# A change to a kernel

A Trainium2 kernel in raw Bass. Each change is traced through the code before it is run; then its result is given, and at the end why.

## The inputs

From the reference program:

~~~python
D_MODEL = 2048
BATCH = 1
SEQ = 512
DEPTH = 1
DEC_BATCH = 8
DEC_SEQ = 1
PAST_LEN = 256
PAGE_SIZE = 128
HEAD_DIM = 64
N_HEADS = 16
D_ATTN = N_HEADS * HEAD_DIM
D_CONV = D_MODEL - D_ATTN
CONV_W = 3
DIL_STEPS = 128
DILATIONS = (1, 4, 16)
WINDOWS = tuple(DIL_STEPS * d for d in DILATIONS)
W_MAX = max(WINDOWS)
N_BUCKETS = 32
MAX_EXACT = N_BUCKETS // 2
MAX_DIST = W_MAX
D_FF = ((8 * D_MODEL + 2) // 3 + 255) // 256 * 256
D_PLE = 256
EPS = 1e-6
SPLITS = [D_ATTN, 2 * D_ATTN, 3 * D_ATTN, 3 * D_ATTN + D_CONV, 3 * D_ATTN + 2 * D_CONV]
D_IN = 3 * D_ATTN + 3 * D_CONV
kernel_name = "hymba_dilated_swa_shortconv_step"
_drawn_inputs = setup_inputs
def setup_inputs(seed: int = 0) -> dict:
    key = jax.random.key(seed)
    ks = jax.random.split(key, 24)
    f32 = jnp.float32
    nrm = lambda k, shape, s=1.0: jax.random.normal(k, shape, f32) * s
    gain = lambda k, shape: 1.0 + 0.05 * jax.random.normal(k, shape, f32)
    L_buf = min(W_MAX, PAST_LEN)
    return {
        "x_prompt": nrm(ks[0], (BATCH, SEQ, D_MODEL)),
        "x_sample": nrm(ks[1], (DEC_BATCH, DEC_SEQ, D_MODEL)),
        "p_prompt": nrm(ks[2], (DEPTH, BATCH, SEQ, D_PLE)),
        "p_sample": nrm(ks[3], (DEPTH, DEC_BATCH, DEC_SEQ, D_PLE)),
        "cache_k": nrm(ks[4], (DEPTH, DEC_BATCH, L_buf, N_HEADS, HEAD_DIM)),
        "cache_v": nrm(ks[5], (DEPTH, DEC_BATCH, L_buf, N_HEADS, HEAD_DIM)),
        "state_conv": nrm(ks[6], (DEPTH, DEC_BATCH, CONV_W - 1, D_CONV)),
        "rel_bias": nrm(ks[7], (N_BUCKETS, N_HEADS), 0.5),
        "g_mix": gain(ks[8], (DEPTH, D_MODEL)),
        "w_in": nrm(ks[9], (DEPTH, D_MODEL, D_IN), D_MODEL ** -0.5),
        "q_norm": gain(ks[10], (DEPTH, HEAD_DIM)),
        "k_norm": gain(ks[11], (DEPTH, HEAD_DIM)),
        "conv_w": nrm(ks[12], (DEPTH, CONV_W, D_CONV), CONV_W ** -0.5),
        "g_attn_out": gain(ks[13], (DEPTH, D_ATTN)),
        "g_conv_out": gain(ks[14], (DEPTH, D_CONV)),
        "w_out": nrm(ks[15], (DEPTH, D_ATTN + D_CONV, D_MODEL), (D_ATTN + D_CONV) ** -0.5),
        "g_ffn": gain(ks[16], (DEPTH, D_MODEL)),
        "w_gate": nrm(ks[17], (DEPTH, D_MODEL, D_FF), D_MODEL ** -0.5),
        "w_up": nrm(ks[18], (DEPTH, D_MODEL, D_FF), D_MODEL ** -0.5),
        "w_down": nrm(ks[19], (DEPTH, D_FF, D_MODEL), D_FF ** -0.5),
        "g_ple": gain(ks[20], (DEPTH, D_MODEL)),
        "w_ple_gate": nrm(ks[21], (DEPTH, D_MODEL, D_MODEL), D_MODEL ** -0.5),
        "w_ple_proj": nrm(ks[22], (DEPTH, D_PLE, D_MODEL), D_PLE ** -0.5),
    }
def setup_inputs(seed=0):
    import zlib
    import numpy as np
    out = dict(_drawn_inputs(seed))
    spreads = {}
    factors = {'g_ple': 21.502}
    for name, (base, spread) in spreads.items():
        noise = np.random.default_rng([zlib.crc32(name.encode()), seed]).standard_normal(out[name].shape)
        drawn = base * np.exp(spread * noise) if base else spread * noise
        out[name] = __import__('jax').numpy.asarray(drawn.astype(out[name].dtype))
    for name, factor in factors.items():
        out[name] = (out[name] * factor).astype(out[name].dtype)
    return out
~~~

## The kernel

This version passes the check below. Parts that the changes do not touch are left out, as marked.

~~~python
from contextlib import ExitStack
import numpy as np
import concourse.bass as bass
from concourse import mybir
F32 = mybir.dt.float32
F32R = mybir.dt.float32r
ALU = mybir.AluOpType
ACT = mybir.ActivationFunctionType
X = mybir.AxisListType.X
P = 128
D_MODEL, SEQ, DEC, PAST = 2048, 512, 8, 256
HEADS, HD = 16, 64
# ... lines 13 to 19 left out
T = SEQ + DEC
HALF = T // 2
KT = D_MODEL // P
KA = D_ATTN // P
KC = D_CONV // P
QB = SEQ // P
# ... lines 26 to 38 left out
ROW_W = PAST + 1
# ... lines 40 to 75 left out
def bucket_table():
    dist = SEQ - 1 - np.arange(BIAS_W)
# ... lines 78 to 99 left out
def build(nc, cache_k, cache_v, state_conv, rel_bias, w_in, w_out, w_down, w_ple_gate, w_gate, w_up,
# ... lines 101 to 103 left out
    skew_dram = nc.dram_tensor("skew_dram", (HEADS, P, SEQ), F32, kind="Internal").ap()
    row_dram = nc.dram_tensor("row_dram", (KA, DEC, 2, ROW_W), F32, kind="Internal").ap()
    p_dram = nc.dram_tensor("p_dram", (KA, DEC, 2, ROW_W), F32, kind="Internal").ap()
    h_dram = nc.dram_tensor("h_dram", (P, KT, T), F32, kind="Internal").ap()
    f_dram = nc.dram_tensor("f_dram", (P, FT, 2, T), F32, kind="Internal").ap()
# ... lines 109 to 119 left out
    rstd = sb("rstd", [P, T])
    gsq = sb("gsq", [P, T])
    tmp = sb("tmp", [P, 4, T])
    headsum = sb("headsum", [P, P])
    half_mask = sb("half_mask", [P, 2])
    state_t = sb("state_t", [P, KC, 2 * DEC])
    odd_minus = sb("odd_minus", [P, KP2])
    row = tmp[0:2 * DEC, 3, 0:ROW_W]
# ... lines 128 to 131 left out
    slots_a = sb("slots_a", [P, KT // 2, 2, T], F32R, lower)
    hid = sb("hid", [P, KT, T], scope=lower)
    mixers = ExitStack()
    sums = sb("sums", [P, 2, T], scope=mixers)
    first_slots = ExitStack()
    slots_c = sb("slots_c", [P, KT // 2, 2, T], F32R, first_slots)
# ... lines 138 to 140 left out
    v_t = sb("v_t", [P, T], scope=mix)
    k_t = sb("k_t", [P, T], scope=mix)
    q_t = sb("q_t", [P, T], scope=mix)
    k_hi2 = sb("k_hi2", [P, 2, SEQ], F32R, mix)
    k_lo2 = sb("k_lo2", [P, 2, SEQ], F32R, mix)
    q_both1 = sb("q_both1", [P, SEQ], F32R, mix)
    v_both = sb("v_both", [P, QB, 2, P], F32R, mix)
    u_t = sb("u_t", [P, 2 + T], scope=mix)
    p_rows = sb("p_rows", [P, DEC, ROW_W], scope=mix)
    skew = p_rows.rearrange("p b i -> p (b i)")[:, 0:2 * SEQ].rearrange("p (e s) -> p e s", e=2)
    prob = sb("prob", [P, 2, SEQ], scope=mix)
# ... lines 152 to 154 left out
    cached = sb("cached", [P, DEC, ROW_W], scope=mix)
    kv = cached.rearrange("p b i -> p (b i)")[:, 0:DEC * PAST].rearrange("p (n f) -> p n f", f=P)
    qkv_s = sb("qkv_s", [P, 3, DEC], scope=mix)
    kq_s = sb("kq_s", [P, DEC], scope=mix)
    kq_pair = sb("kq_pair", [P, DEC, 2], scope=mix)
    key_sc = sb("key_sc", [P, KCACHE, 2 * DEC], scope=mix)
    row_bias = sb("row_bias", [2 * DEC, ROW_W], scope=mix)
    row_stats = sb("row_stats", [2 * DEC, 3], scope=mix)
    mix.close()
    start = ExitStack()
    sb("below_x", [P, 3, T], scope=start)
# ... lines 166 to 179 left out
    slots_b = sb("slots_b", [P, 21, 2, T], F32R, down)
# ... lines 181 to 186 left out
    sig_t = sb("sig_t", [P, 2, T], scope=upper)
    up_t = sb("up_t", [P, 2, T], scope=upper)
    upper.close()
    early = ExitStack()
    sb("below_q", [P, KT + KA - 1, T], scope=early)
    q_both = (sb("q_both0", [P, SEQ], F32R, early), q_both1)
    early.close()
    after = ExitStack()
    proj = sb("proj", [P, KT, T], scope=after)
# ... lines 196 to 199 left out
    def o_low(final):
        return (v_t if final else gate_t)[:, 0:SEQ]
# ... lines 202 to 253 left out
    s_unit = sem("unit_multiplied")
    s_read = sem("product_read")
# ... lines 256 to 262 left out
    d_bias, d_skew, d_rows = sem("bias_stored"), sem("skew_stored"), sem("row_bias_stored")
# ... lines 264 to 274 left out
    s_rden, s_prob, s_pt, s_pthi, s_pt2, s_pv, s_o = (sem("row_sum_inverted"), sem("probabilities"),
# ... lines 276 to 278 left out
    s_qb, s_mul, s_key, s_str, s_row, s_sexp, s_out = (
        sem("q_spread"), sem("keys_times_q"), sem("key_scores"), sem("samples_transposed"),
        sem("row_step"), sem("row_exponentials"), sem("sample_step"))
    d_p, l_p_rows = sem("sample_probs_stored"), sem("sample_probs_landed")
# ... lines 283 to 313 left out
    def _(sp):
# ... lines 315 to 320 left out
        def load_x(g):
            sp.dma_start(hid[:, g * XP:(g + 1) * XP, :], x_tiles[:, g * XP:(g + 1) * XP, :]).then_inc(l_x[g], 16)
# ... lines 323 to 366 left out
        sp.wait_ge(s_o, 2 * KA)
        sp.wait_ge(s_out, 3 * KA)
# ... lines 369 to 416 left out
        sp.dma_start(y_tiles[:, KT - 1, :], hid[:, KT - 1, :]).then_inc(d_last, 16)
    @block.tensor
    def _(pe):
        mm = nc.tensor.matmul
        def unit(at, u, operand, tiles, slot, first, last, ready=None, between=None, n0=0, signal=True, to=None):
            pe.wait_ge(s_wlo, at.count(u))
            to = acc_of(slot) if to is None else to
# ... lines 424 to 444 left out
        def column_sums(tile):
            for b in range(QB):
                mm(aux[:, BANK_D, b:b + 1], tile[:, b * P:(b + 1) * P], ones[:, 0:1], start=True, stop=True)
            return mm(aux[0:DEC, BANK_D, QB:QB + 1], tile[:, SEQ:T], ones[:, 0:1], start=True, stop=True)
# ... lines 449 to 452 left out
        def attention(a, g, final=False):
            if g in (3, 5, 7, 9):
# ... lines 455 to 458 left out
                if pair_of == 2:
                    pe.wait_ge(s_o, 2 * a + 1)
# ... lines 461 to 477 left out
                done.then_inc(s_pt, 1)
            if g <= 7:
                e, qb = g // QB, g % QB
                if g == 0:
                    pe.wait_ge(s_root, 2 * a + 2)
                    pe.wait_ge(s_qk2, 2 * a + 2)
                    pe.wait_ge(s_khi2, a + 1)
                else:
                    pe.wait_ge(s_biased, 8 * a + g)
                out, q = aux[:, BANK_S, 0:(qb + 1) * P], q_both[e][:, qb * P:(qb + 1) * P]
                mm(out, q, k_hi2[:, e, 0:(qb + 1) * P], start=True, stop=False)
                done = mm(out, q, k_lo2[:, e, 0:(qb + 1) * P], start=False, stop=True)
                done.then_inc(s_score, 1)
            if g in (1, 2):
                if g == 1:
                    pe.wait_ge(s_cols, 3 * a + 3)
                if g == 2:
                    pe.wait_ge(s_mul, 2 * a + 1)
                for b in range(4):
                    n = 4 * (g - 1) + b
                    done = nc.tensor.transpose(aux[:, BANK_D, b * P:(b + 1) * P],
                                               qkv_s[:, 0, n:n + 1].broadcast_to([P, P]), ident[:, :])
                done.then_inc(s_qb, 1)
            if g == 5:
                pe.wait_ge(s_key, 4 * a + 4)
                for t in range(KCACHE):
                    nc.tensor.transpose(aux[0:2 * DEC, BANK_D, t * P:(t + 1) * P], key_sc[:, t, :], ident[:, :])
                mm(aux[0:2 * DEC, BANK_D, PAST:PAST + 1], kq_pair[:, :, :], ones[:, 0:1],
                   start=True, stop=True).then_inc(s_str, 1)
        def heads(j, a, g):
            if g == 8:
                if a is not None:
                    pe.wait_ge(s_biased, 8 * a + 8)
# ... lines 511 to 519 left out
            if g == 10:
                if a is not None:
# ... lines 522 to 528 left out
        def pair(at, j, a):
            for g in range(PAIR_UNITS):
                n = g // 2
                if g % 2 == 0 and (a is not None or n >= 2):
                    pe.wait_ge(s_read, 6 * j + (n - 1))
                unit(at, g, mixed, range(g % 2 * KU, (g % 2 + 1) * KU), n % 2, g % 2 == 0, g % 2 == 1,
                     (s_x, g * KU + 1) if a is None and g < 2 else None)
                if a is None and g == 5:
# ... lines 537 to 539 left out
                if a is None and g == 6:
# ... lines 541 to 544 left out
                    nc.tensor.transpose(aux[:, BANK_D, 0:DEC], gsq[0:DEC, QB:QB + 1].broadcast_to([DEC, P]),
                                        ident[0:DEC, 0:DEC]).then_inc(s_xspread, 1)
                if a is not None:
# ... lines 548 to 571 left out
        nc.tensor.transpose(aux[:, BANK_D, 0:DEC], gsq[0:DEC, QB:QB + 1].broadcast_to([DEC, P]),
                            ident[0:DEC, 0:DEC]).then_inc(s_wide, 1)
        for i in range(2, KT):
            if i == 2:
                pe.wait_ge(s_v2, KA)
                pe.wait_ge(s_o, 2 * (KA - 1))
# ... lines 578 to 582 left out
            if 3 <= i <= PAIR_UNITS + 2:
                attention(KA - 1, i - 3, final=True)
# ... lines 585 to 629 left out
        def gate_up(at, it, r, fresh=False):
            first = fresh and r == 0
# ... lines 632 to 652 left out
        for r in range(TURN):
            gate_up(Span(U_G), 0, r, fresh=True)
# ... lines 655 to 711 left out
    def _(act):
        on = nc.scalar.activation
        def split(at, u, width=UNIT):
# ... lines 715 to 717 left out
            on(whi[:, u % HILO, 0:width], wraw[:, u % RAW, 0:width], ACT.Copy).then_inc(s_whi, 1)
        def root_of(tile, width):
            return on(halves(tile[:, :]), aux_sum, ACT.Sqrt, bias=EPS, scale=1.0 / width)
        def attention(a, g, final=False):
            if 1 <= g <= 8:
# ... lines 723 to 727 left out
                on(pthi[:, 0:c % QB + 1, c % 2, :], aux[:, BANK_T, 0:w].rearrange("p (k f) -> p k f", f=P), ACT.Copy
                   ).then_inc(s_pthi, 1)
            if g in (5, 9):
                e = (g - 5) // 4
                if e == 0:
                    if final:
                        act.wait_ge(d_v, 16 * KA)
                    else:
                        act.wait_ge(s_conv, a + 1)
                act.wait_ge(s_pv, 4 * a + 2 * (e + 1))
                on(o_low(final)[e * HD:(e + 1) * HD, :], aux[(1 - e) * HD:(2 - e) * HD, BANK_O, :], ACT.Copy).then_inc(s_olow, 1)
            if g <= 7:
                w = (g % QB + 1) * P
                act.wait_ge(s_nmax, 8 * a + (g + 1))
                on(prob[:, g % 2, 0:w], prob[:, g % 2, 0:w], ACT.Exp, bias=stats[:, 0:1],
                   accum_out=stats[:, 1:2]).then_inc(s_exp, 1)
            if g == 5:
# ... lines 745 to 750 stand in the diff
            on(q_both[1][HD:P, :], q_t[HD:P, 0:SEQ], ACT.Copy).then_inc(s_qkhi, 1)
        def heads(j, a, g, last):
            if g == 7:
                if a is not None:
                    act.wait_ge(s_ssq, 2 * j)
                act.wait_ge(s_read, 6 * j + 3)
                if a is None:
                    act.wait_ge(s_vkq, 3)
                on(sq[:, :], k_t[:, :], ACT.Square).then_inc(s_sq, 1)
            if g == 8:
                act.wait_ge(s_ssq, 2 * j + 1)
                if a is not None:
# ... lines 763 to 766 left out
                on(sq[:, :], q_t[:, :], ACT.Square).then_inc(s_sq, 1)
                act.wait_ge(s_qk, 2 * j + 1)
                if a is not None:
                    act.wait_ge(s_score, 8 * a + 8)
                for e in range(2):
                    rows = slice(e * HD, (e + 1) * HD)
                    done = on(k_hi2[rows, e, :], k_t[rows, 0:SEQ], ACT.Copy)
                done.then_inc(s_qkhi, 1)
                for e in range(2):
                    rows = slice((1 - e) * HD, (2 - e) * HD)
                    done = on(k_hi2[rows, e, :], k_t[e * HD:(e + 1) * HD, 0:SEQ], ACT.Copy)
# ... lines 778 to 781 left out
            if g == 10:
                act.wait_ge(s_nat, j + 1)
                if a is not None:
                    act.wait_ge(s_pv, 4 * a + 4)
                    act.wait_ge(s_v2, j)
                for e in range(2):
                    own = slice(e * HD, (e + 1) * HD)
                    done = on(v_both[:, :, e, own], aux[:, BANK_T, :].rearrange("p (b f) -> p b f", b=QB)[:, :, own],
                              ACT.Copy)
# ... lines 791 to 793 left out
        def pair(at, j, a, last=False):
            for g in range(PAIR_UNITS):
                split(at, g + HILO)
                if a is None and g < 4:
                    for t in X_SQUARES[g]:
                        square_x(t)
                if a is None and g == 5:
                    act.wait_ge(s_nsum, N_X)
                    on(gsq[:, 0:QB], aux[:, BANK_D, 0:QB], ACT.Sqrt, bias=EPS, scale=1.0 / D_MODEL)
                    on(gsq[0:DEC, QB:QB + 1], aux[0:DEC, BANK_D, QB:QB + 1], ACT.Sqrt, bias=EPS, scale=1.0 / D_MODEL
                       ).then_inc(s_nroot, 1)
                if a is not None:
                    attention(a, g)
                heads(j, a, g, last)
                if last and g == 10:
                    act.wait_ge(s_unit, U_CONV - 1)
                    for c in range(KC - 1):
                        act.wait_ge(s_conv, c + 1)
                        conv_hi(c)
        def conv_hi(c):
            operand_hi(c, hid[:, KA + c, :], ROWS["conv"] + c).then_inc(s_xhi, 1)
        def operand_hi(m, source, gain):
            return on(mixed(m)[:, 0, :], source, ACT.Copy, scale=cols[:, gain:gain + 1])
        act.dma_start(cols[:, :], gains).then_inc(l_gains, 16)
        for g in range(1, PIECES, 2):
            act.dma_start(hid[:, g * XP:(g + 1) * XP, :], x_tiles[:, g * XP:(g + 1) * XP, :]).then_inc(l_x[g], 16)
        act.dma_start(state_t[:, :, :], old_state).then_inc(l_state, 16)
        act.wait_ge(l_gains, 16)
        for t in range(KT):
            if t % XP == 0:
                act.wait_ge(l_x[t // XP], 16)
            operand_hi(t, hid[:, t, :], ROWS["mix"] + t).then_inc(s_xhi, 1)
            if t == 4:
                act.wait_ge(s_table, 1)
                on(bias_sb.rearrange("h (a w) -> h a w", a=2), aux[0:HEADS, BANK_S:BANK_D + 1, 0:BIAS_W // 2], ACT.Copy
# ... lines 829 to 833 left out
        def square_x(t):
            if t > 2:
                act.wait_ge(s_xadd, t - 2)
            on(x_sum if t == 0 else tmp[:, t % 2, :], hid[:, t, :], ACT.Square).then_inc(s_xsq, 1)
# ... lines 838 to 840 left out
        pair(Span((KA - 1) * PAIR_UNITS), KA - 1, KA - 2, last=True)
        at = Span(U_CONV)
        act.wait_ge(s_conv, KC)
        conv_hi(KC - 1)
        for i in range(KT):
            if i == 0:
                act.wait_ge(s_nsum, N_CONV)
                on(gsq[:, 0:QB], aux[:, BANK_D, 0:QB], ACT.Sqrt, bias=EPS, scale=1.0 / D_CONV)
                on(gsq[0:DEC, QB:QB + 1], aux[0:DEC, BANK_D, QB:QB + 1], ACT.Sqrt, bias=EPS, scale=1.0 / D_CONV
                   ).then_inc(s_nroot, 1)
            split(at, i + HILO)
            if 3 <= i <= PAIR_UNITS + 2:
                attention(KA - 1, i - 3, final=True)
            if i < KA - 1:
                operand_hi(KC + i, hid[:, i, :], ROWS["attn"] + i).then_inc(s_xhi, 1)
            if i == 1:
                q_hi(KA - 1)
            if i == 13:
                act.wait_ge(s_o, 2 * KA)
                act.wait_ge(s_out, 3 * KA)
                operand_hi(KT - 1, hid[:, KA - 1, :], ROWS["attn"] + KA - 1).then_inc(s_xhi, 1)
            if i == KT - 1:
                act.wait_ge(s_nsum, N_ATTN)
                root_of(rstd_attn, D_ATTN).then_inc(s_nroot, 1)
        def block_hi(at, it, r, v):
            w = 7 * r + v
# ... lines 867 to 880 left out
            on(whi[:, w % HILO, :], source, ACT.Copy).then_inc(s_whi, 1)
        def half_scaled(p):
# ... lines 883 to 886 left out
            on(b12[:, p % 2, :], hid[:, 2 * p, HALF:T], ACT.Copy, scale=cols[:, g0:g0 + 1]).then_inc(s_b12, 1)
        def even_top_hi(p):
            g0 = ROWS["ffn"] + 2 * p
            return on(part_hi(p, 0, 1).squeeze(1), hid[:, 2 * p, 0:HALF], ACT.Copy, scale=cols[:, g0:g0 + 1])
        def odd_hi(p):
            g1 = ROWS["ffn"] + 2 * p + 1
            return on(part_hi(p, 1, 3), halves(hid[:, 2 * p + 1, :]), ACT.Copy, scale=cols[:, g1:g1 + 1])
        def sums_hi(p):
            act.wait_ge(s_parts, 4 * p + 4)
            for first, last, source in sum_groups(p):
                done = on(part_hi(p, first, last), source, ACT.Copy)
            done.then_inc(s_xphi, 1)
        def square_h(i):
# ... lines 900 to 902 left out
            on(acc_h if i == 0 else gsq[:, :], hid[:, i, :], ACT.Square).then_inc(s_hsq, 1)
# ... lines 904 to 930 left out
        def gate_up(at, it, r, fresh=False, last=False):
            i = it * 2 + r // 2
            gate_set = tmp[:, r // 2 * 2:r // 2 * 2 + 2, :]
            first = fresh and r == 0
            for u in range(7):
                w = 7 * r + u
                act.wait_ge(s_unit, at.count(w))
                if u == 0:
# ... lines 939 to 941 left out
                    on(q1_t, bank(Z_), ACT.Copy).then_inc(s_cp, 1)
                if u == 2:
                    if r % 2 == 0:
                        if not fresh:
                            act.wait_ge(d_flo[r // 2], it * 16)
                        to = gate_set[:, 0, 0:HALF]
                    else:
                        if not (fresh and r == 1):
                            act.wait_ge(s_f, i * 3 - 1)
                        to = up_t[:, 0, 0:HALF]
                    on(to, first_to(2) if first else bank(Z_), ACT.Copy).then_inc(s_cp, 1)
# ... lines 953 to 963 left out
                if r % 2 == 1 and u == 0:
                    act.wait_ge(s_sc, it * 4 + r)
                    if fresh and r == 1:
# ... lines 967 to 970 left out
                    on(sig_t[:, :, :], gate_set, ACT.Sigmoid).then_inc(s_sig, 1)
                if r % 2 == 0 and u == 1 and not first:
                    hidden_hi(it * 2 + r // 2 - 1, tmp[:, (r // 2 + 1) % 2 * 2:(r // 2 + 1) % 2 * 2 + 2, :])
        def hidden_hi(i, source):
            act.wait_ge(s_f, i * 3 + 2)
            on(sig_t[:, :, :].bitcast(F32R), source, ACT.Copy).then_inc(s_fhi, 1)
        for r in range(TURN):
            gate_up(Span(U_G), 0, r, fresh=True)
# ... lines 979 to 985 left out
        def first_copy(i, b):
            m = i * 4 + b
            act.wait_ge(s_unit, m + (U_D + 1))
            on(halves(hid[:, m, :]), first_down(b), ACT.Copy).then_inc(s_read, 1)
# ... lines 990 to 1000 left out
        for c in range(1, CHUNKS):
            if c == CHUNKS - 1:
                act.wait_ge(l_p, 16)
                act.wait_ge(s_unit, U_CHUNK[c])
                for t in range(KP):
                    on(p_slot(t)[:, 0, :], p_t[:, t, :], ACT.Copy).then_inc(s_phi, 1)
            with act.Fori(0, KT // 2) as i:
# ... lines 1008 to 1010 left out
                for b in range(2):
                    split(at, HILO + 2 + b)
                    if c == CHUNKS - 1:
                        m = i * 2 + b
                        act.wait_ge(s_read, i * 2 + (T_PLE - KT + b + 1))
                        on(slots_b[:, bass.ds(m + 1, 1), 0, :].squeeze(1), hid[:, m, :], ACT.Copy,
# ... lines 1017 to 1021 left out
        def gate(i, last_turn=False):
            at = Span(U_GATE, 4, i)
            for b in range(2):
# ... lines 1025 to 1027 left out
                on(act_t[:, :], res[:, 0, :], ACT.Sigmoid).then_inc(s_sig, 1)
# ... lines 1029 to 1034 left out
    def _(dve):
        V = nc.vector
# ... lines 1037 to 1040 left out
        def scaled(out, slot, by, source=None):
            return V.tensor_tensor(halves(out), acc_of(slot) if source is None else source, halves(by[:, :]), ALU.mult)
        def operand_lo(m, source, gain):
            return V.scalar_tensor_tensor(mixed(m)[:, 1, :], source, cols[:, gain:gain + 1],
                                          mixed(m)[:, 0, :].bitcast(F32), ALU.mult, ALU.subtract)
        def attention(a, g, final=False):
# ... lines 1047 to 1052 left out
            if g == 5 or g == 9:
# ... lines 1054 to 1056 left out
                V.tensor_tensor(hid[rows, a, 0:SEQ], aux[rows, BANK_O, :], o_low(final)[rows, :], ALU.add).then_inc(s_o, 1)
            if g <= 7:
# ... lines 1059 to 1062 left out
                if g >= 2:
                    dve.wait_ge(s_pt, 8 * a + (g - 1))
                dve.wait_ge(s_score, 8 * a + (g + 1))
                V.scalar_tensor_tensor(buf, aux[:, BANK_S, 0:w], HD ** -0.5, skew[:, e, SEQ - w:SEQ],
                                       ALU.mult, ALU.add).then_inc(s_biased, 1)
                dve.wait_ge(s_biased, 8 * a + (g + 1))
                V.tensor_reduce(stats[:, 0:1], buf, X, ALU.max, negate=True).then_inc(s_nmax, 1)
            if g <= 7:
                buf = prob[:, g % 2, 0:(g % QB + 1) * P]
                dve.wait_ge(s_exp, 8 * a + (g + 1))
                V.reciprocal(stats[:, 2:3], stats[:, 1:2]).then_inc(s_rden, 1)
                dve.wait_ge(s_rden, 8 * a + (g + 1))
                V.tensor_scalar(buf, buf, stats[:, 2:3], None, ALU.mult).then_inc(s_prob, 1)
            if g == 1:
                dve.wait_ge(s_qb, 2 * a + 1)
                dve.wait_ge(l_kc, 16 * a + 16)
                keys_times_q(0).then_inc(s_mul, 1)
            if g == 2:
                dve.wait_ge(s_qb, 2 * a + 2)
                keys_times_q(1).then_inc(s_mul, 1)
            if g == 3:
                dve.wait_ge(s_mul, 2 * a + 2)
                for t in range(KCACHE):
                    V.tensor_reduce(key_sc[:, t, :].rearrange("p (b e) -> p b e", b=DEC),
                                    kv.rearrange("p (b t) (e d) -> p b t e d", t=KCACHE, e=2)[:, :, t, :, :],
                                    X, ALU.add).then_inc(s_key, 1)
                V.tensor_tensor(kq_s[:, :], qkv_s[:, 0, :], qkv_s[:, 1, :], ALU.mult).then_inc(s_key, 1)
                dve.wait_ge(s_key, 4 * a + 3)
                V.tensor_tensor(kq_pair[:, :, :], kq_s[:, :].unsqueeze(2).broadcast_to([P, DEC, 2]),
                                half_mask[:, :].unsqueeze(1).broadcast_to([P, DEC, 2]), ALU.mult).then_inc(s_key, 1)
            if g == 5:
                dve.wait_ge(l_row, 16 * a + 16)
                dve.wait_ge(s_str, a + 1)
                V.scalar_tensor_tensor(row[:, :], aux[0:2 * DEC, BANK_D, 0:ROW_W], HD ** -0.5, row_bias[:, :],
                                       ALU.mult, ALU.add).then_inc(s_row, 1)
                dve.wait_ge(s_row, 4 * a + 1)
                V.tensor_reduce(row_stats[:, 0:1], row[:, :], X, ALU.max, negate=True).then_inc(s_row, 1)
            if g == 6:
                dve.wait_ge(s_sexp, a + 1)
                V.reciprocal(row_stats[:, 2:3], row_stats[:, 1:2]).then_inc(s_row, 1)
                dve.wait_ge(s_row, 4 * a + 3)
                V.tensor_scalar(row[:, :], row[:, :], row_stats[:, 2:3], None, ALU.mult).then_inc(s_row, 1)
# ... lines 1105 to 1116 stand in the diff
                                   .unsqueeze(2).broadcast_to([P, 4, KCACHE, P]), ALU.mult)
        def norm_q(j, a):
            norm_head(q_t, ROWS["q"], 2 * j + 1)
            V.tensor_copy(qkv_s[:, 0, :], q_t[:, SEQ:T]).then_inc(s_cols, 1)
            if a is not None:
                dve.wait_ge(s_out, 3 * a + 1)
            V.tensor_copy(qkv_s[:, 2, :], v_t[:, SEQ:T]).then_inc(s_cols, 1)
        def q_lo(j):
            dve.wait_ge(s_qkhi, 2 * j + 2)
            for e in range(2):
                rows, others = slice(e * HD, (e + 1) * HD), slice((1 - e) * HD, (2 - e) * HD)
                done = V.tensor_tensor(q_both[e][others, :], q_t[rows, 0:SEQ], q_both[e][rows, :].bitcast(F32),
                                       ALU.subtract)
            done.then_inc(s_qk2, 1)
# ... lines 1131 to 1138 left out
        def heads(j, a, g, last):
            if a is None and g == 5:
                dve.wait_ge(d_bias, 16)
                V.memset(u_t[:, 0:2], 0.0).then_inc(s_pad, 1)
            if g == 1:
                dve.wait_ge(s_unit, 12 * j + 2)
                if a is None:
# ... lines 1146 to 1149 left out
            if g == 3:
                dve.wait_ge(s_unit, 12 * j + 4)
                if a is None:
# ... lines 1153 to 1156 left out
            if a is None and g < 4:
                for t in X_SQUARES[g]:
                    if t > 0:
# ... lines 1160 to 1162 left out
                        V.tensor_tensor(x_sum, x_sum, tmp[:, t % 2, :], ALU.add).then_inc(s_xadd, 1)
            if g == 5:
                dve.wait_ge(s_unit, 12 * j + 6)
                if a is None:
# ... lines 1167 to 1169 left out
                    V.reciprocal(gsq[0:DEC, QB:QB + 1], gsq[0:DEC, QB:QB + 1]).then_inc(s_ninv, 1)
# ... lines 1171 to 1173 left out
            if a is None and g == 6:
                dve.wait_ge(s_xspread, 1)
                V.tensor_copy(rstd[:, 0:SEQ], aux[:, BANK_S, :])
                V.tensor_copy(rstd[:, SEQ:T], aux[:, BANK_D, 0:DEC]).then_inc(s_xwide, 1)
                dve.wait_ge(s_xwide, 1)
                dve.wait_ge(s_read, 3)
                for tile in (k_t, q_t, v_t):
                    V.tensor_tensor(tile[:, :], tile[:, :], rstd[:, :], ALU.mult).then_inc(s_vkq, 1)
            if g == 7:
                dve.wait_ge(s_unit, 12 * j + 8)
                if a is not None:
                    dve.wait_ge(s_conv, j)
                scaled(conv[:, :], 1, rstd).then_inc(s_read, 1)
            if g == 9:
                dve.wait_ge(s_unit, 12 * j + 10)
                scaled(gate_t[:, :], 0, rstd).then_inc(s_read, 1)
                dve.wait_ge(s_read, 6 * j + 5)
                if a is not None:
                    dve.wait_ge(d_u, 16 * j)
                V.tensor_tensor(u_t[:, 2:2 + T], conv[:, :], gate_t[:, :], ALU.mult).then_inc(s_u, 1)
                if not last:
                    norm_q(j, a)
            if g == 8:
                norm_head(k_t, ROWS["k"], 2 * j)
                V.tensor_copy(qkv_s[:, 1, :], k_t[:, SEQ:T]).then_inc(s_cols, 1)
                dve.wait_ge(s_qkhi, 2 * j + 1)
                for e in range(2):
                    rows, others = slice(e * HD, (e + 1) * HD), slice((1 - e) * HD, (2 - e) * HD)
                    for to in (rows, others):
                        done = V.tensor_tensor(k_lo2[to, e, :], k_t[rows, 0:SEQ], k_hi2[rows, e, :].bitcast(F32),
                                               ALU.subtract)
                done.then_inc(s_qk2, 1)
            if g == 10 and not last:
                v_lo(j)
                conv_taps(j, a)
                q_lo(j)
            if g == 11:
                dve.wait_ge(s_unit, 12 * j + 12)
                dve.wait_ge(s_u, j + 1)
                scaled(gate_t[:, :], 1, rstd).then_inc(s_read, 1)
                if last:
                    v_lo(j)
                    conv_taps(j, a)
                dve.wait_ge(s_read, 6 * j + 6)
                dve.wait_ge(s_tap, 5 * j + 5)
                V.tensor_tensor(hid[:, j + KA, :], conv[:, :], gate_t[:, :], ALU.mult).then_inc(s_conv, 1)
        def conv_taps(j, a):
            def tap(t):
                return cols[:, bass.ds(j + (ROWS["taps"] + t * KC), 1)]
            old = state_t[:, j, :].rearrange("p (b t) -> p b t", t=2)
            if a is None:
                dve.wait_ge(s_pad, 1)
            dve.wait_ge(s_u, j + 1)
            V.tensor_scalar(conv[:, :], u_t[:, 2:2 + T], tap(2), None, ALU.mult).then_inc(s_tap, 1)
            for n, t in enumerate((1, 0)):
                dve.wait_ge(s_tap, 5 * j + (2 * n + 1))
                V.scalar_tensor_tensor(conv[:, 0:SEQ], u_t[:, t:t + SEQ], tap(t), conv[:, 0:SEQ],
                                       ALU.mult, ALU.add).then_inc(s_tap, 1)
                V.scalar_tensor_tensor(conv[:, SEQ:T], old[:, :, t], tap(t), conv[:, SEQ:T],
                                       ALU.mult, ALU.add).then_inc(s_tap, 1)
        def norm_head(tile, gain, n):
            dve.wait_ge(s_root, n + 1)
            V.reciprocal(qk_rstd[:, :], qk_rstd[:, :]).then_inc(s_inv, 1)
            dve.wait_ge(s_inv, n + 1)
            V.scalar_tensor_tensor(tile[:, :], tile[:, :], cols[:, gain:gain + 1], qk_rstd[:, :],
                                   ALU.mult, ALU.mult).then_inc(s_qk, 1)
            dve.wait_ge(s_qk, n + 1)
        def pair(at, j, a, last=False):
            for g in range(PAIR_UNITS):
                if not (last and g == PAIR_UNITS - 1):
                    split(at, g + HILO)
                if a is not None:
                    attention(a, g)
                heads(j, a, g, last)
                if last and g == 10:
                    for c in range(KC - 1):
                        conv_lo(c)
            if last:
                conv_lo(KC - 1)
                split(at, PAIR_UNITS - 1 + HILO)
        def conv_lo(c):
            dve.wait_ge(s_xhi, KT + c + 1)
            operand_lo(c, hid[:, KA + c, :], ROWS["conv"] + c).then_inc(s_x, 1)
        V.memset(ones[:, :], 1.0).then_inc(s_const, 1)
        V.memset(rel[BUCKETS:BUCKETS + 1, :], 1.0).then_inc(s_const, 1)
        V.memset(acc_conv, 0.0).then_inc(s_const, 1)
        V.memset(acc_attn, 0.0).then_inc(s_const, 1)
# ... lines 1261 to 1264 left out
        for t in range(KT):
            dve.wait_ge(s_xhi, t + 1)
            operand_lo(t, hid[:, t, :], ROWS["mix"] + t).then_inc(s_x, 1)
# ... lines 1268 to 1279 left out
        for i in range(KT):
            m = (KA + i) % KT
            if i == 0:
                dve.wait_ge(s_nroot, N_CONV)
                V.reciprocal(gsq[:, 0:QB], gsq[:, 0:QB])
                V.reciprocal(gsq[0:DEC, QB:QB + 1], gsq[0:DEC, QB:QB + 1]).then_inc(s_ninv, 1)
                dve.wait_ge(s_wide, 1)
                V.tensor_copy(rstd[:, 0:SEQ], aux[:, BANK_S, :])
                V.tensor_copy(rstd[:, SEQ:T], aux[:, BANK_D, 0:DEC]).then_inc(s_wide, 1)
# ... lines 1289 to 1292 left out
            if i > 0:
                dve.wait_ge(s_h, i)
            scaled(act_t[:, :], i % 2, rstd, spare if i == 2 else None).then_inc(s_read, 1)
            dve.wait_ge(s_read, T_CONV + i + 1)
            dve.wait_ge(l_res[i % 2], 16 * (i // 2 + 1))
            if i == KT - 1:
                dve.wait_ge(s_sqs, SQ_CONV + 1)
            V.tensor_tensor(hid[:, m, :], act_t[:, :], res[:, i % 2, :], ALU.add).then_inc(s_h, 1)
            if i == 0:
                split(at, HILO)
            if i == 1:
                norm_q(KA - 1, KA - 2)
            if 3 <= i <= PAIR_UNITS + 2:
                attention(KA - 1, i - 3, final=True)
            if i < KA - 1 or i == 13:
                t = min(i, KA - 1)
                dve.wait_ge(s_xhi, KT + KC + t + 1)
                operand_lo(KC + t, hid[:, t, :], ROWS["attn"] + t).then_inc(s_x, 1)
            if i == 1:
                q_lo(KA - 1)
            if i == KT - 1:
                dve.wait_ge(s_nroot, N_ATTN)
                V.reciprocal(rstd_attn[:, :], rstd_attn[:, :]).then_inc(s_ninv, 1)
        def block_sum(at, it, r, n):
            nn = it * 4 + r
            if n == 1:
                dve.wait_ge(l_21, nn * 16 + 16)
                dve.wait_ge(l_22[r % 2], it * 32 + (r // 2 * 16 + 16))
# ... lines 1321 to 1335 left out
            V.tensor_tensor(out, a, b, ALU.add).then_inc(s_sum, 1)
# ... lines 1337 to 1351 left out
        def parts_added(p):
# ... lines 1353 to 1359 left out
            V.scalar_tensor_tensor(to[1], hid[:, 2 * p, 0:HALF], g0, half, ALU.mult, ALU.subtract
                                   ).then_inc(s_parts, 1)
            V.scalar_tensor_tensor(to[3], hid[:, 2 * p + 1, HALF:T], g1_minus, half, ALU.mult, ALU.add
                                   ).then_inc(s_parts, 1)
            dve.wait_ge(s_parts, 4 * p + 1)
            V.scalar_tensor_tensor(to[0], hid[:, 2 * p + 1, HALF:T], g1, to[1], ALU.mult, ALU.add
                                   ).then_inc(s_parts, 1)
            dve.wait_ge(s_parts, 4 * p + 3)
            V.scalar_tensor_tensor(to[2], hid[:, 2 * p + 1, 0:HALF], g1, to[0], ALU.mult, ALU.subtract
                                   ).then_inc(s_parts, 1)
        def even_top_lo(p):
            g0 = cols[:, ROWS["ffn"] + 2 * p:ROWS["ffn"] + 2 * p + 1]
            return V.scalar_tensor_tensor(part_lo(p, 0, 1).squeeze(1), hid[:, 2 * p, 0:HALF], g0,
                                          part_hi(p, 0, 1).squeeze(1).bitcast(F32), ALU.mult, ALU.subtract)
        def odd_lo(p):
            g1 = cols[:, ROWS["ffn"] + 2 * p + 1:ROWS["ffn"] + 2 * p + 2]
            return V.scalar_tensor_tensor(part_lo(p, 1, 3), halves(hid[:, 2 * p + 1, :]), g1,
                                          part_hi(p, 1, 3).bitcast(F32), ALU.mult, ALU.subtract)
# ... lines 1378 to 1382 left out
        def square_added(m):
# ... lines 1384 to 1386 left out
            V.tensor_tensor(acc_h, acc_h, gsq[:, :], ALU.add).then_inc(s_hsum, 1)
        V.tensor_scalar(odd_minus[:, :], cols[:, ROWS["ffn"]:ROWS["ffn"] + KT].rearrange("p (n a) -> p n a", a=2)[:, :, 1],
                        -1.0, None, ALU.mult).then_inc(s_minus, 1)
        dve.wait_ge(s_ninv, N_ATTN)
        dve.wait_ge(s_minus, 1)
        for m in range(KT):
# ... lines 1393 to 1396 left out
            V.tensor_tensor(hid[:, m, :], act_t[:, :], hid[:, m, :], ALU.add).then_inc(s_h, 1)
# ... lines 1398 to 1430 left out
        def hidden_last(i, gate_set):
            dve.wait_ge(s_sc, i * 2 + 2)
            dve.wait_ge(s_f, i * 3 + 1)
            V.tensor_tensor(gate_set, gate_set, up_t[:, :, :], ALU.mult).then_inc(s_f, 1)
# ... lines 1435 to 1437 left out
        def gate_up(at, it, r, fresh=False, last=False):
# ... lines 1439 to 1442 left out
            first = fresh and r == 0
            for u in range(7):
# ... lines 1445 to 1455 left out
                if u == 5:
                    V.tensor_tensor(v3_t, bank(X_), v2_t, ALU.add).then_inc(s_ev, 1)
                    dve.wait_ge(s_cp, it * 8 + (2 * r + 2))
                    dve.wait_ge(s_ev, it * 24 + (6 * r + 2))
                    V.tensor_tensor(tile[:, 1, HALF:T], bank(X_), v25_t, ALU.add).then_inc(s_ev, 1)
                    dve.wait_ge(s_ev, it * 24 + (6 * r + 3))
                    V.tensor_tensor(tile[:, 1, 0:HALF], bank(W_), v3_t, ALU.add).then_inc(s_ev, 1)
                if u == 6:
                    V.tensor_tensor(tile[:, 0, HALF:T], bank(Y_), v25_t, ALU.subtract).then_inc(s_ev, 1)
# ... lines 1465 to 1470 left out
                    V.tensor_tensor(tile, tile, rstd[:, :].unsqueeze(1).broadcast_to([P, 2, T]), ALU.mult
# ... lines 1472 to 1482 left out
                if r % 2 == 1 and u == 1:
                    dve.wait_ge(s_sig, i + 1)
                    V.tensor_tensor(gate_set, gate_set, sig_t[:, :, :], ALU.mult).then_inc(s_f, 1)
                if r % 2 == 0 and u == 2 and not first:
                    hidden_lo(it * 2 + r // 2 - 1, set_before)
        for r in range(TURN):
            gate_up(Span(U_G), 0, r, fresh=True)
# ... lines 1490 to 1502 left out
        for c in range(1, CHUNKS):
# ... lines 1504 to 1508 left out
            def down_pair(c, i, final=False):
                at = Span(U_CHUNK[c] + 4 * i) if final else Span(U_CHUNK[c], 4, i)
                split(at, HILO)
                split(at, HILO + 1)
                for b in range(2):
# ... lines 1514 to 1519 left out
                    V.tensor_tensor(halves(hid[:, m, :]), acc_of(b), halves(hid[:, m, :]), ALU.add).then_inc(s_read, 1)
                    split(at, HILO + 2 + b)
                    if c == 1:
                        dve.wait_ge(s_read, m + (T_D + KT + 1))
                        dve.wait_ge(l_res[b], i * 16 + (16 * (KT // 2) + 16))
                        V.tensor_tensor(hid[:, m, :], res[:, b, :], hid[:, m, :], ALU.add).then_inc(s_h, 1)
                    if c == CHUNKS - 1 and not final:
                        ple_lo(m)
            def ple_lo(m):
                slot = slots_b[:, bass.ds(m + 1, 1), :, :].squeeze(1)
                dve.wait_ge(s_xhi, m + (2 * KT + 1))
                V.scalar_tensor_tensor(slot[:, 1, :], hid[:, m, :], cols[:, bass.ds(m + ROWS["ple"], 1)],
                                       slot[:, 0, :].bitcast(F32), ALU.mult, ALU.subtract).then_inc(s_x, 1)
# ... lines 1533 to 1535 left out
            else:
                with dve.Fori(0, KT // 2 - 1) as i:
                    down_pair(c, i)
                down_pair(c, KT // 2 - 1, final=True)
# ... lines 1540 to 1555 left out
        def gate(i, first_turn=False, last_turn=False):
            at = Span(U_GATE, 4, i)
            for b in range(2):
# ... lines 1559 to 1566 left out
                V.tensor_tensor(res[:, 1, :], proj[:, m, :], act_t[:, :], ALU.mult).then_inc(s_y, 1)
                dve.wait_ge(s_y, m * 2 + 1)
                V.tensor_tensor(hid[:, m, :], res[:, 1, :], hid[:, m, :], ALU.add).then_inc(s_y, 1)
# ... lines 1570 to 1576 left out
    def _(pool):
        G = nc.gpsimd
        def apart():
            pool.sem_inc(s_passed, 1)
        def add_squares(total, tile, before):
            pool.wait_ge(s_sqs, before)
            G.tensor_tensor(gsq[:, :], tile, tile, ALU.mult).then_inc(s_sqs, 1)
            pool.wait_ge(s_sqs, before + 1)
            G.tensor_tensor(total, total, gsq[:, :], ALU.add).then_inc(s_sqs, 1)
# ... lines 1586 to 1590 left out
        def load_skew(a):
            pool.dma_start(skew[:, :, :], skew_dram[bass.ds(a * 2, 2)].rearrange("e p y -> p e y")).then_inc(l_skew, 16)
        def load_values(a):
            pool.wait_ge(s_key, 4 * a + 2)
            apart()
            pool.dma_start(cached[:, :, 0:PAST], cache_v[:, bass.ds(a, 1), :, :].squeeze(1)).then_inc(l_vc, 16)
        def store_probs(a):
            pool.wait_ge(s_row, 4 * a + 4)
            apart()
            pool.dma_start(p_dram[bass.ds(a, 1)].squeeze(0).rearrange("b e i -> (b e) i"), row[:, :]).then_inc(d_p, 16)
        def load_probs(a):
            pool.wait_ge(d_p, 16 * a + 16)
            pool.wait_ge(s_biased, 8 * a + 8)
            for e in range(2):
                apart()
                pool.dma_start(p_rows[e * HD:(e + 1) * HD, :, :],
                               p_dram[bass.ds(a, 1), :, e, :].broadcast_to([HD, DEC, ROW_W])).then_inc(l_p_rows, 16)
        def attention(a, fresh=False):
            load_values(a)
            if fresh:
                store_skew(8, 10)
                store_skew(10, 12)
            pool.wait_ge(s_row, 4 * a + 1)
            apart()
            load_bias(a + 1)
            if fresh:
# ... lines 1617 to 1630 stand in the diff
        def store_rows(j):
            pool.wait_ge(s_read, 6 * j + 1)
            apart()
            pool.dma_start(v_tiles[:, bass.ds(j, 1), :].squeeze(1), v_t[:, :]).then_inc(d_v, 16)
            pool.wait_ge(s_qk, 2 * j + 1)
            apart()
            pool.dma_start(k_tiles[:, bass.ds(j, 1), :].squeeze(1), k_t[:, :]).then_inc(d_k, 16)
            pool.wait_ge(s_u, j + 1)
            apart()
            pool.dma_start(u_tail[:, bass.ds(j, 1), :].squeeze(1), u_t[:, SEQ:T + 2]).then_inc(d_u, 16)
# ... lines 1641 to 1649 left out
        def store_skew(first, last):
            shifted = bias_dram[first:last, P - 1:P - 1 + SEQ]
            shifted = bass.AP(tensor=shifted.tensor, offset=shifted.offset,
                              ap=[[BIAS_W, last - first], [-1, P], [1, SEQ]])
            pool.dma_start(skew_dram[first:last], shifted).then_inc(d_skew if first < KA else d_skew2, 16)
        store_skew(0, 2)
        for e in range(2):
            rows = bias_dram[e:HEADS:2, PAST - 1:PAST - 1 + ROW_W]
            pool.dma_start(row_dram[:, :, e, :], rows.unsqueeze(1).broadcast_to([KA, DEC, ROW_W])).then_inc(d_rows, 16)
# ... lines 1659 to 1661 left out
        pool.wait_ge(d_skew, 16)
        load_skew(0)
        pool.wait_ge(s_const, CONSTANTS)
        pool.wait_ge(s_xspread, 1)
        for n in range(1, 4):
            pool.wait_ge(s_unit, 4 + n)
            store_skew(2 * n, 2 * n + 2)
# ... lines 1669 to 1672 left out
        add_squares(acc_conv, hid[:, KA, :], SQ_X)
        def pair(a, fresh=False):
            attention(a, fresh)
            store_rows(a + 1)
            pool.wait_ge(s_conv, a + 2)
            add_squares(acc_conv, hid[:, a + (KA + 1), :], 4 * a + (SQ_X + 4))
        pair(0, fresh=True)
# ... lines 1680 to 1682 left out
        for i in range(KT):
# ... lines 1684 to 1694 left out
            if i == KT - 1:
                pool.wait_ge(s_o, 2 * KA)
                pool.wait_ge(s_out, 3 * KA)
                add_squares(acc_attn, hid[:, KA - 1, :], SQ_CONV)
# ... lines 1699 to 1701 left out
        for m in range(KT):
            pool.wait_ge(s_h, m + (KT + 1))
            if m % 4 == 3:
                pool.dma_start(h_dram[:, m - 3:m + 1, :], hid[:, m - 3:m + 1, :]).then_inc(d_h[m // 4], 16)
        def store_hidden(i, s):
            pool.wait_ge(s_f, i * 3 + 3)
            apart()
# ... lines 1709 to 1713 left out
        def corner(it, r):
            tile = tmp[:, r // 2 * 2, 0:HALF] if r % 2 == 0 else up_t[:, 0, 0:HALF]
            pool.wait_ge(s_cp, it * 8 + (2 * r + 2))
            G.tensor_tensor(tile, tile, q1_t, ALU.add).then_inc(s_c11, 1)
        def corners(it, fresh=False):
            for r in range(TURN):
                corner(it, r)
                if r % 2 == 0 and not (fresh and r == 0):
                    store_hidden(it * 2 + (r // 2 - 1), (r // 2 + 1) % 2)
        corners(0, fresh=True)
# ... lines 1724 to 1739 left out
        with pool.Fori(0, KT) as m:
            pool.wait_ge(s_read, m + (T_PLE - KT + 1))
            add_squares(acc_h, hid[:, m, :], m * 2 + SQ_FFN)
        with pool.Fori(0, KT - 1) as m:
            pool.wait_ge(s_y, m * 2 + 2)
            apart()
            pool.dma_start(y_tiles[:, bass.ds(m, 1), :].squeeze(1), hid[:, bass.ds(m, 1), :].squeeze(1)).then_inc(d_y, 16)
# ... lines 1747 to 1750 left out
def laid_out(inputs):
# ... lines 1752 to 1760 left out
    old = given["state_conv"][0].reshape(2 * DEC, D_CONV)
# ... lines 1762 to 1768 left out
    values = np.ascontiguousarray(given["cache_v"][0].reshape(DEC, PAST, KA, 2, HD).transpose(3, 4, 2, 0, 1)
                                  ).reshape(P, KA, DEC, PAST)
    return {**weights, "in_cache_v": values, "in_x_tiles": tiles(x), "in_p_tiles": tiles(p), "in_old_state": tiles(old),
            "in_gains": np.ascontiguousarray(np.concatenate(rows).T)}
def kernel(**inputs):
# ... lines 1774 to 1782 left out
    outs = dict(y_tiles=(P, KT, T), k_tiles=(P, KA, T), v_tiles=(P, KA, T), u_tail=(P, KC, 2 + DEC),
                old_passed=(DEC, D_CONV))
# ... lines 1785 to 1792 left out
    return (y[None, :SEQ], y[SEQ:, None], k[:SEQ].reshape(1, 1, SEQ, HEADS, HD), v[:SEQ].reshape(1, 1, SEQ, HEADS, HD),
            u[None, None, :2], k[SEQ:].reshape(1, DEC, 1, HEADS, HD), v[SEQ:].reshape(1, DEC, 1, HEADS, HD),
            conv_sample[None])
~~~

## The check

Each version is built for the chip and then run in the instruction-level simulator with its race detector on. The run must end, and the outputs must be finite and agree with the reference within bounds. A version can fail by a data race, a semaphore race, a deadlock, NaN or inf, wrong values, a read of memory that it has not written, or a refusal by the build. The simulator fills memory that was never written with NaN and refuses most reads of bytes that still belong to an earlier tile. The race detector takes semaphore waits and drains, with what follows from them, as order. Queue order serves between TensorE's matmuls and transposes, except in the row-tile case below; on another engine it does not order a compute instruction's write after an earlier compute instruction's read, whatever the distance. It also counts as data races, when nothing orders them, two engines on one PSUM bank and 32-partition quadrant, reads included; two matmuls from different row tiles of one tiling mode into one bank and quadrant; and two Pool instructions in which different Q7 cores both read or both write the same 16 partitions, the cores being counted from each operand's start partition. A wait on an engine's compute instruction covers its earlier compute instructions. Most reads of SBUF or PSUM bytes last written under another tensor's name are refused, padding included.

## Change 1, to the kernel above

~~~diff
--- before.py
+++ after.py
@@ -745,6 +745,11 @@
                 act.wait_ge(s_row, 4 * a + 2)
                 on(row[:, :], row[:, :], ACT.Exp, bias=row_stats[:, 0:1], accum_out=row_stats[:, 1:2]
                    ).then_inc(s_sexp, 1)
+            if g == (9 if final else 11):
+                act.wait_ge(s_out, 3 * a + 2)
+                for b in range(DEC):
+                    done = on(cached[:, b, :], cached[:, b, :], ACT.Copy, accum_out=hid[:, a, SEQ + b:SEQ + b + 1])
+                done.then_inc(s_out, 1)
         def q_hi(j):
             act.wait_ge(s_qk, 2 * j + 2)
             on(q_both[0][0:HD, :], q_t[0:HD, 0:SEQ], ACT.Copy)
@@ -1105,12 +1110,10 @@
             if g == 8:
                 dve.wait_ge(l_vc, 16 * a + 16)
                 V.tensor_copy(cached[:, :, PAST], qkv_s[:, 2, :]).then_inc(s_out, 1)
-            if g == 9:
+            if g == (9 if final else 11):
                 dve.wait_ge(l_p_rows, 32 * a + 32)
                 dve.wait_ge(s_out, 3 * a + 1)
                 V.tensor_tensor(cached[:, :, :], cached[:, :, :], p_rows[:, :, :], ALU.mult).then_inc(s_out, 1)
-                dve.wait_ge(s_out, 3 * a + 2)
-                V.tensor_reduce(hid[:, a, SEQ:T], cached[:, :, :], X, ALU.add).then_inc(s_out, 1)
         def keys_times_q(e):
             part = kv.rearrange("p (b t) f -> p b t f", t=KCACHE)[:, 4 * e:4 * e + 4, :, :]
             return V.tensor_tensor(part, part, aux[:, BANK_D, :].rearrange("p (b f) -> p b f", b=4)
@@ -1617,14 +1620,15 @@
                 store_skew(12, 14)
             store_probs(a)
             load_probs(a)
+            if fresh:
+                store_skew(14, 16)
+                pool.wait_ge(d_skew, 16 * 4)
+            pool.wait_ge(s_out, 3 * a + 2)
+            apart()
+            load_skew(a + 1)
             pool.wait_ge(s_out, 3 * a + 3)
             apart()
             load_keys(a + 1)
-            if fresh:
-                store_skew(14, 16)
-            if fresh:
-                pool.wait_ge(d_skew, 16 * 4)
-            load_skew(a + 1)
             pool.wait_ge(s_o, 2 * a + 2)
             pool.wait_ge(s_out, 3 * a + 3)
             add_squares(acc_attn, hid[:, a, :], 4 * a + (SQ_X + 2))
~~~

### Trace

1. The hunks, in order.
 - ACT `attention`: at g = 11 (9 when final) it adds a wait on `s_out` and eight in-place Copies of `cached[:, b, :]`. Each has `accum_out` into `hid[:, a, SEQ+b]`, and the last increments `s_out`.
 - DVE `attention`: the multiply moves from g = 9 to 11 (9 when final). The wait on 3a+2, the reduce and its increment go.
 - - Pool: `store_skew(14, 16)`, the `d_skew` wait and `load_skew(a + 1)` move ahead of `load_keys`, with `load_skew(a + 1)` behind `s_out >= 3a+2` and an `apart()`.

2. Counts of `s_out`. For a = 0 the DVE copy at g = 8 gives 1, the multiply waits 1 and gives 2, and ACT waits 2 and gives 3. For a = 3 the values are 10, 11, 12; for a = 7 they are 22, 23, 24. `done` is the eighth Copy, so each a still adds three.

3. Two engines now increment one semaphore. Can DVE's next g = 8 copy add its one before ACT's third? That copy follows `dve.wait_ge(l_vc, 16 * a + 16)`. The values DMA for a+1 is issued after Pool passed `s_out >= 3a+3` before `load_keys(a + 1)`. ACT's increment therefore precedes it, and no wait can be met by a different set of increments.

4. Operands of the Copies. They are fp32 SBUF, with identical input and output APs and a [P, 1] accumulator output. The Trainium skill's activation-table page says the accumulator adds fp32 results along the free dim, so each sum covers 257 products. Columns 0..255 come from the values DMA, column 256 from the g = 8 copy, and all pass through the multiply. `s_out >= 3a+2` covers that write, which itself waited 3a+1 and `l_p_rows`. Values agree with the removed reduce apart from summation order.

5. Does anything overwrite `cached` during the Copies? `load_keys(a + 1)` waits 3a+3, and `load_values(a + 1)` comes later. DVE's key multiply waits `l_kc`. Closed.

6. Reads of `hid[:, a, SEQ:T]`. Pool's `add_squares` waits 3a+3. ACT's own `operand_hi(KC + i, hid[:, i, :])` is now a same-engine read after write, and ACT queue order alone is not enough.
 - Tightest is i = 6, which needs `s_out` 21. Pool waited 21 before the keys DMA for a = 7.
 - DVE waits `l_kc` 128 at g = 1. Its g = 2 step then raises `s_nmax` to 59, which ACT waits on at i = 5. That orders i = 6.
 - For i = 5, `s_out` 18 is covered by the same chain one pair earlier; smaller i are older.
 - a = 7 is read at i = 13 behind `act.wait_ge(s_out, 3 * KA)`. DVE's `operand_lo` waits `s_xhi`.

7. Writes over `hid`. Old x reads by ACT and DVE in the first pair precede ACT's write at j = 1, through `s_xsq`, `s_x` and the DVE/PE results ACT waits on. Later DVE residual writes reach m = 0 at i = 8, after `s_xhi` for tile 0. They reach m = 7 at i = 15, after the i = 13 `s_xhi` wait and the `s_sqs` wait. DVE's `s_o` writes touch only 0:SEQ.

8. `skew` aliases `p_rows`. Can the earlier `load_skew` overwrite rows still needed? The last reader of `p_rows` is the multiply, and its increment is the one 3a+2 waits for. The new ACT Copies do not read it. For a = 0 the load reads `skew_dram[2:4]`; four stores use `d_skew`, giving 64, and that wait still precedes it. `store_skew(14, 16)` uses `d_skew2`, only issued earlier.

9. Could the delay from g = 9 to 11 make a cycle?
 - DVE g = 9 waits `d_u` 16j, from the preceding pair's `store_rows`. `norm_q` waits only 3a+1, from g = 8.
 - DVE's multiply at g = 11 needs `l_p_rows`, which depends on `s_biased` 8a+8 and `d_p`, both earlier.
 - ACT's g = 11 split precedes its `s_out` wait, and DVE's split precedes its multiply.
 - In the last pair, `conv_lo` for c < 7 needs ACT's g = 10 work, where ACT waits `s_conv` up to 7 from pair 6. DVE's g = 11 split comes after `conv_lo(KC - 1)`. That needs ACT to leave g = 11, whose `s_out` wait needs only the multiply already issued.
 - Final: ACT's `o_low` Copy comes before its `s_out` wait, and DVE's `s_o` add before the multiply. No cycle appears in the printed lines; some heads lines are left out.

10. Removed DVE wait on 3a+2: it served the reduce. Later DVE writes near it are `gate_t`, `conv`, `hid[:, j+KA]`, none touching `cached` or `p_rows`. `qkv_s[:, 2, :]` is rewritten behind 3a+1. The extra `apart()` adds to `s_passed`, for which no wait is printed.

11. No fault was found. The riskiest access is ACT's read of its own accumulator output in `hid[:, 6, SEQ:T]`, closed by `act.wait_ge(s_nmax, 8 * a + (g + 1))` at i = 5 through `l_kc` and Pool's `s_out` wait. The forecast is a pass.

Verdict before the run: it passes the check (chance of passing: 84 in 100).

### Result

The version failed with a data race.

~~~text
RaceCondition: Single-core race (core 0)
WRITE(tmp) without proper synchronization with prior op READ(tmp) which is DVE instruction #169, but this WRITE is only synchronized with DVE instructions through #162.
Prior Instruction I-8532 : DVE TensorTensor out=[dt.float32@hid_set:R[DVE_tmp_8537][[8320, 64], [1, 512]]] in=[dt.float32@aux_set+132608:[[2048, 64], [1, 512]], dt.float32@tmp_set+133640:[[2080, 64], [1, 512]]] op=AluOpType.add  update:S[attention_read]++1
Current Instruction I-8542 : DVE TensorTensor wait:S[unit_multiplied]>=R[DVE_tmp_8539] out=[dt.float32@tmp_set+520:[[2080, 128], [1, 520]]] in=[dt.float32@acc_set:[[2048, 128], [512, 2], [1, 260]], dt.float32@rstd_set:[[520, 128], [1, 520]]] op=AluOpType.mult  update:S[product_read]++1
~~~

## Trying a fix

The message names two DVE instructions. Prior #169, which raises `attention_read` (`s_o`), is the e = 1 add at g = 9. It reads `o_low` at tmp_set+133640 = 64 * 2080 + 520, partitions 64 to 127 of the second tile of `tmp`. The current write starts at +520, reads acc_set+0 and raises `product_read`, so it is `scaled(gate_t[:, :], 0, rstd)` at g = 9. It is ordered only through #162. Before the change, the multiply followed the add and `dve.wait_ge(s_out, 3 * a + 2)` waited for it, covering the add. Moving the multiply and dropping that wait exposed the overwrite. A repair can complete the add before this write. Its count is 2a+2, so that wait goes in `heads`. Later writes there follow `s_read >= 6j+5`; the final pass has the `s_xhi` wait at i = 13.

~~~diff
--- before.py
+++ after.py
@@ -1190,4 +1190,6 @@
             if g == 9:
                 dve.wait_ge(s_unit, 12 * j + 10)
+                if a is not None:
+                    dve.wait_ge(s_o, 2 * a + 2)
                 scaled(gate_t[:, :], 0, rstd).then_inc(s_read, 1)
                 dve.wait_ge(s_read, 6 * j + 5)
~~~

The new wait covers the e = 1 add and every earlier DVE instruction before `gate_t` is overwritten. The two adds of each pair give `s_o` exactly 2a+2, both already issued by DVE, so no deadlock and no count change arise; the first pair skips the wait. The remaining risk is a second fault hidden behind this early one, such as ACT's accumulator writes to `hid` or left-out lines that relied on the removed wait. Chance of passing: 82 in 100.

The patched version passed the check.

The run confirms that with `dve.wait_ge(s_o, 2 * a + 2)` no race remains that the check reports; the patched version was not run on a chip. The patch cures the fault, since the wait supplies real order between the read and the write. It gives up only the overlap of the add with the write to `gate_t`, and the change stays whole. The wait could also stand right after the add in `attention`.

## Why change 1 failed

The deciding rule is in the check's text: outside TensorE, queue order does not order a compute instruction's write after an earlier compute instruction's read, whatever the distance, and a wait on an engine's compute instruction covers its earlier compute instructions. In the first kernel the second half of that rule protected these lines, because the removed `s_out` wait was on a DVE instruction issued after the read.

Whether a chip would be harmed is unclear and not run. The Trainium skill's VectorE page reports a measured stale same-engine read after write on DVE; the pair here is a write after a read, so that measurement does not settle it.

The trace in hindsight. Step 10 went wrong: "Removed DVE wait on 3a+2: it served the reduce. Later DVE writes near it are `gate_t`, `conv`, `hid[:, j+KA]`, none touching `cached` or `p_rows`." It assumed that a wait protects only the operands of the instruction after it. The step even named `gate_t` but compared it only with `cached` and `p_rows`.

`return (v_t if final else gate_t)[:, 0:SEQ]` was printed, and so were both instructions, with no printed wait on the add left between them. Step 9 looked at the same g = 9 for a cycle only; its `d_u` and `norm_q` waits come after the `gate_t` write and could not help.

Step 11 therefore named the wrong access as riskiest. The counts in steps 2 and 6 (`s_out` 21, `l_kc` 128, `s_nmax` 59) recount correctly.

To carry over. When a change deletes or moves a semaphore wait, list every earlier read and write that the wait covered, and check that each is still ordered before the next conflicting access to its tile, following aliases such as `o_low`. Not only the operands of the removed instruction count.
